# A change to a kernel

A Trainium2 kernel in Tile for eight cores. Each change is traced through the code before it is run; then its result is given, and at the end why.

## The inputs

From the reference program:

~~~python
D_MODEL = 2048
BATCH = 1
SEQ = 256
DEPTH = 2
N_DIFF_HEADS = 4
DIFF_HEAD_DIM = 128
DIFF_V_DIM = 2 * DIFF_HEAD_DIM
N_DIFF_MAPS = 2 * N_DIFF_HEADS
Q_BLOCK = 128
N_RET_HEADS = 4
RET_KEY_DIM = 256
RET_V_DIM = 256
RET_CHUNK = 128
ROPE_BASE = 10000.0
NUM_BUCKETS = 32
MAX_DISTANCE = 128
POOL_WINDOWS = (2, 4, 8, 16)
N_POOL_GROUPS = 4
POOL_GROUP_DIM = D_MODEL // N_POOL_GROUPS
D_FF = 5632
CONV_WIDTH = 3
EPS = 1e-6
NEG_INF = -1e30
DIFF_QK_WIDTH = N_DIFF_HEADS * 2 * DIFF_HEAD_DIM
DIFF_V_WIDTH = N_DIFF_HEADS * DIFF_V_DIM
RET_QK_WIDTH = N_RET_HEADS * RET_KEY_DIM
RET_V_WIDTH = N_RET_HEADS * RET_V_DIM
IN_SPLITS = (DIFF_QK_WIDTH, DIFF_QK_WIDTH, DIFF_V_WIDTH,
             RET_QK_WIDTH, RET_QK_WIDTH, RET_V_WIDTH, RET_V_WIDTH)
IN_WIDTH = sum(IN_SPLITS)
MIX_WIDTH = DIFF_V_WIDTH + RET_V_WIDTH
N_PAR_LAYERS = (DEPTH + 1) // 2
N_POOL_LAYERS = DEPTH // 2
kernel_name = "hybrid_diffattn_retention_pool_convffn"
_drawn_inputs = setup_float32
def setup_float32(seed: int = 0) -> dict:
    key = jax.random.key(0)
    ks = jax.random.split(key, 20)
    f32 = jnp.float32
    nrm = lambda k, shape, s: jax.random.normal(k, shape, f32) * s
    return {
        "x": nrm(ks[0], (BATCH, SEQ, D_MODEL), 1.0),
        "rel_bias": nrm(ks[1], (NUM_BUCKETS, N_DIFF_MAPS), 0.5),
        "mix_norm": 1.0 + nrm(ks[2], (DEPTH, D_MODEL), 0.02),
        "ffn_norm": 1.0 + nrm(ks[3], (DEPTH, D_MODEL), 0.02),
        "final_norm": 1.0 + nrm(ks[4], (D_MODEL,), 0.02),
        "w_in": nrm(ks[5], (N_PAR_LAYERS, D_MODEL, IN_WIDTH), D_MODEL ** -0.5),
        "w_out": nrm(ks[6], (N_PAR_LAYERS, MIX_WIDTH, D_MODEL), MIX_WIDTH ** -0.5),
        "lam_q1": nrm(ks[7], (N_PAR_LAYERS, DIFF_HEAD_DIM), 0.1),
        "lam_k1": nrm(ks[8], (N_PAR_LAYERS, DIFF_HEAD_DIM), 0.1),
        "lam_q2": nrm(ks[9], (N_PAR_LAYERS, DIFF_HEAD_DIM), 0.1),
        "lam_k2": nrm(ks[10], (N_PAR_LAYERS, DIFF_HEAD_DIM), 0.1),
        "diff_subln": 1.0 + nrm(ks[11], (N_PAR_LAYERS, DIFF_V_DIM), 0.02),
        "pool_w": nrm(ks[12], (N_POOL_LAYERS, N_POOL_GROUPS, POOL_GROUP_DIM, POOL_GROUP_DIM), POOL_GROUP_DIM ** -0.5),
        "pool_scale": 1.0 + nrm(ks[13], (N_POOL_LAYERS, D_MODEL), 0.02),
        "w_up": nrm(ks[14], (DEPTH, D_MODEL, 2 * D_FF), D_MODEL ** -0.5),
        "conv_w": nrm(ks[15], (DEPTH, CONV_WIDTH, 2 * D_FF), CONV_WIDTH ** -0.5),
        "conv_b": nrm(ks[16], (DEPTH, 2 * D_FF), 0.01),
        "w_down": nrm(ks[17], (DEPTH, D_FF, D_MODEL), D_FF ** -0.5),
    }
def setup_float32(seed=0):
    import zlib
    import numpy as np
    out = dict(_drawn_inputs(seed))
    spreads = {}
    factors = {'ffn_norm': 3.319,
     'final_norm': 2.865,
     'lam_k1': 3.146,
     'lam_q2': 3.07,
     'diff_subln': 5.341,
     'pool_scale': 4.934,
     'conv_b': 6.905}
    for name, (base, spread) in spreads.items():
        noise = np.random.default_rng([zlib.crc32(name.encode()), seed]).standard_normal(out[name].shape)
        drawn = base * np.exp(spread * noise) if base else spread * noise
        out[name] = __import__('jax').numpy.asarray(drawn.astype(out[name].dtype))
    for name, factor in factors.items():
        out[name] = (out[name] * factor).astype(out[name].dtype)
    return out
def setup_inputs():
    return {k: jnp.asarray(v).astype(jnp.bfloat16) for k, v in setup_float32(0).items()}
~~~

## The kernel

This version passes the check below.

~~~python
import math
import ml_dtypes
import numpy as np
import concourse.bass as bass
import concourse.tile as tile
from concourse import mybir
C8 = ("core_a", "core_b", "hbm")
GROUPS = [list(range(8))]
BF = mybir.dt.bfloat16
F32 = mybir.dt.float32
ALU = mybir.AluOpType
ACT = mybir.ActivationFunctionType
AX = mybir.AxisListType
ET = mybir.EngineType
D = 2048
KB = 16
FPC = 704
DFF = 5632
EPS = 1e-6
LAM_INIT = 0.8 - 0.6 * math.exp(-0.3 * 0)
WINDOWS = (2, 4, 8, 16)
def input_shard_spec():
    return {
        "rel_bias": (None, ("core_b", "hbm")),
        "w_out": (None, None, C8),
        "w_down": (None, None, C8),
        "pool_w": (None, ("core_a", "core_b"), None, "hbm"),
        "pool_scale": (None, C8),
        "ffn_norm": (None, C8),
        "final_norm": (C8,),
    }
def _bf(a):
    return np.ascontiguousarray(np.asarray(a, np.float32).astype(ml_dtypes.bfloat16))
def _bucket(dist):
    if dist < 16:
        return dist
    large = 16 + int(np.float32(np.log(np.float32(dist / 16.0))) / np.float32(math.log(8.0)) * np.float32(16))
    return min(large, 31)
def _consts():
    tok = np.arange(128)
    ident = np.eye(128)
    flip = np.eye(128)[::-1]
    cb = np.concatenate([ident, flip], axis=1)
    pb = np.zeros((128, 4, 3, 128))
    for g, w in enumerate(WINDOWS):
        for half in range(2):
            t = np.arange(128) + 128 * half
            cnt = np.minimum(t + 1.0, float(w))
            src = np.arange(128)[:, None] + 128 * half
            m = ((src <= t[None, :]) & (src > t[None, :] - w)) / cnt[None, :]
            m = m - (src == t[None, :])
            pb[:, g, half, :] = m
            if half == 1:
                srcp = np.arange(128)[:, None]
                pb[:, g, 2, :] = ((srcp > t[None, :] - w)) / cnt[None, :]
    oh = np.zeros((32, 384))
    mask = np.zeros((2, 384))
    for t in range(384):
        dist = 255 - t
        if dist >= 0:
            oh[_bucket(dist), t] = 1.0
        else:
            mask[:, t] = -1e30
    pos = np.arange(256, dtype=np.float32)
    inv = (1.0 / (np.float32(10000.0) ** np.linspace(0.0, 1.0, 128, dtype=np.float32))).astype(np.float32)
    ang = (inv[:, None] * pos[None, :]).astype(np.float32)
    rope = np.concatenate([np.cos(ang), np.sin(ang)], axis=1).astype(np.float32)
    dec = np.zeros((128, 8, 2, 128), np.float64)
    j = np.arange(128)[:, None]
    i = np.arange(128)[None, :]
    for c in range(8):
        lg = math.log(1.0 - 2.0 ** (-5.0 - (c % 4)))
        dec[:, c, 0, :] = np.where(i >= j, np.exp(np.maximum(i - j, 0) * lg), 0.0) / 16.0
        dec[:, c, 1, :] = np.exp((128 + i - j) * lg) / 16.0
    return dict(cb=_bf(cb), pb=_bf(pb.reshape(128, -1)), oh=_bf(oh), mask=mask.astype(np.float32),
                rope=rope, dec=dec.reshape(128, -1).astype(np.float32))
def kernel(tc: tile.TileContext, ins: dict, outs: list) -> None:
    nc = tc.nc
    pid = nc.partition_id()
    C = {k: nc.inline_tensor(v, name="cst_" + k) for k, v in _consts().items()}
    with (
        tc.sbuf_pool(name="wp", bufs=1) as wp,
        tc.sbuf_pool(name="cp", bufs=1) as cp,
        tc.sbuf_pool(name="ap", bufs=1) as ap,
        tc.psum_pool(name="ps", bufs=1) as ps,
        tc.tile_pool(name="dram", bufs=1, space=bass.MemoryType.DRAM) as dp,
    ):
        with tc.manual_schedule():
            _emit(tc, nc, pid, C, ins, outs, wp, cp, ap, ps, dp)
def _emit(tc, nc, pid, C, ins, outs, wp, cp, ap, ps, dp):
    V, A, G, PE, SP = nc.vector, nc.scalar, nc.gpsimd, nc.tensor, nc.sync
    early = tc.sbuf_pool(name="ep", bufs=1)
    ep = early.__enter__()
    turn = [0]
    def acc(name, shape=(128, 512), dt=F32):
        turn[0] += 1
        return ps.tile(list(shape), dt, name=name, tag=f"acc{turn[0] % 4}", bufs=1)
    def ups(name):
        return ps.tile([128, 2, 256], F32, name=name, tag="u", bufs=2)
    def tps(name, shape=(128, 512), dt=F32):
        return ps.tile(list(shape), dt, name=name, tag="t", bufs=2)
    xb = [[ap.tile([128, 8, 258], BF, name=f"x{t}_{i}") for i in range(2)] for t in range(2)]
    CUT = (0, 3, 5, 6)
    ra = [[ap.tile([128, 8, (CUT[i + 1] - CUT[i]) * 128], BF, name=f"ra{t}_{i}") for i in range(3)] for t in range(2)]
    wd0 = [wp.tile([128, n, 256], BF, name=f"wd0_{q}") for q, n in enumerate((20, 20, 8))]
    x0 = [wd0[0][:, 8 * t:8 * t + 8, :].rearrange("p a b -> p (a b)") for t in range(2)]
    junk = [wd0[1][:, 4 * i:4 * i + 4, :].rearrange("p a b -> p (a b)") for i in range(2)]
    shared = [b for p in xb + ra for b in p]
    ctx = tc.collective(replica_groups=GROUPS, shared_outs=[b[:] for b in shared], sems=23)
    cx = ctx.__enter__()
    sem = list(cx.sems)
    plan = [3, 5, 8, 10, 0, 0, 2, 1, 3, 0, 0, 5, 7, 11, 0]
    rest = []
    def exch(buf, src, by):
        s = sem.pop(0)
        inc = cx.remote_dma_broadcast_einops(buf, src, remote_sem=s, repeat="R p f -> S p R f")
        cx.wait_inc(s, inc, acquire=[buf])
        n = plan.pop(0) if plan else 0
        if n:
            hold.append(by)
        for f in rest[:n]:
            f()
        del rest[:n]
    wis = [wp.tile([128, 4 * 1408], BF, name=f"wi{q}", tag="wa", bufs=8) for q in range(4)]
    tails = [w[:, 5120:5632] for w in wis]
    wzt = cp.tile([128, 512], BF, name="wzt")
    wz = wzt[:]
    V.memset(wz, 0.0)
    scr = [wd0[2][0:8].rearrange("p a b -> p (a b)"), wd0[1][0:32, 8:12, :].rearrange("p a b -> p (a b)")]
    loads, hold = [], []
    mhalf = cp.tile([128, 1], F32, name="mhalf")
    V.memset(mhalf[:], -0.5)
    def wload(out, in_, ahead=800000):
        d = SP.dma_start(out=out, in_=in_)
        if hold:
            tc.add_manual_dep(d.ins, hold.pop().ins.name,
                              mybir.DependencyInfo(mybir.DependencyClass.Sync, mybir.DependencyReason.DATA),
                              reason="behind an exchange")
        size = 2
        for n in out.shape:
            size *= n
        held = 0
        for prev, n in reversed(loads):
            if held >= ahead:
                tc.add_manual_dep(d.ins, prev.ins.name,
                                  mybir.DependencyInfo(mybir.DependencyClass.Sync, mybir.DependencyReason.DATA),
                                  reason="limits the loads queued ahead of an exchange")
                break
            held += n
        loads.append((d, size))
        return d
    def load_x(t, a, b, eng=SP):
        for c in range(a, b):
            eng.dma_start(out=x0[t][:, c * 1024:(c + 1) * 1024],
                         in_=ins["x"][0, t * 128:(t + 1) * 128, c * 1024:(c + 1) * 1024])
    cb = cp.tile([128, 256], BF, name="cb")
    gn0 = ep.tile([18, 128], BF, name="gn0")
    load_x(0, 0, 2)
    A.dma_start(out=cb[:], in_=C["cb"][:, :])
    A.dma_start(out=gn0[0:16, :], in_=ins["mix_norm"][0, :].rearrange("(k d) -> k d", d=128))
    A.dma_start(out=gn0[16:18, :], in_=ins["diff_subln"][0, :].rearrange("(k d) -> k d", d=128))
    ident, flip = cb[:, 0:128], cb[:, 128:256]
    tl = cp.tile([128, 1], F32, name="tl")
    A.activation(tl[:], mhalf[:], ACT.Exp)
    oh = scr[1][0:32, 0:384]
    A.dma_start(out=oh, in_=C["oh"][:, :])
    rb = ep.tile([32, 2], BF, name="rb")
    A.dma_start(out=rb[:], in_=ins["rel_bias"][:, :])
    f2 = [ep.tile([128, 2, 256], F32, name=f"f2{t}") for t in range(2)]
    mk = f2[1][0:2].rearrange("p a b -> p (a b)")[:, 0:384]
    A.dma_start(out=mk, in_=C["mask"][:, :])
    cw = scr[0][0:8, 0:1408]
    lamv = tails[1][0:1, :].rearrange("p (a b) -> p a b", a=4)
    for n, nm in enumerate(("lam_q1", "lam_k1", "lam_q2", "lam_k2")):
        G.dma_start(out=lamv[:, n, :], in_=ins[nm][0:1, :])
    rope = ep.tile([128, 2, 256], F32, name="rope")
    xo2 = cp.tile([128, 2, 256], BF, name="xo2")
    xo = [xo2[:, t, :] for t in range(2)]
    gt = cp.tile([128, 5, 256], BF, name="gt")
    dec = ep.tile([128, 2, 128], F32, name="dec")
    def load_small():
        A.dma_start(out=dec[:], in_=C["dec"][:, bass.ds(pid * 256, 256)].rearrange("p (s t) -> p s t", s=2))
        for src, r0, r1 in ((ins["conv_w"][:, :, :].rearrange("l t f -> (l t) f"), 0, 6), (ins["conv_b"][:, :], 6, 8)):
            A.dma_start(out=cw[r0:r1, :].rearrange("r (s f) -> r s f", s=2), in_=src.rearrange("r (s f) -> r s f", s=2)[:, :, bass.ds(pid * FPC, FPC)])
    grow = wd0[1][0:1, 12:17, :]
    for n, src in enumerate((ins["ffn_norm"][0:1, :], ins["mix_norm"][1:2, bass.ds(pid * 256, 256)], ins["ffn_norm"][1:2, :],
                             ins["final_norm"][:].rearrange("(a d) -> a d", a=1), ins["pool_scale"][0:1, :])):
        G.dma_start(out=grow[:, n, :], in_=src)
    def gains(a, b):
        p = ps.tile([128, b - a, 256], F32, name=f"gain{a}", tag="u", bufs=2)
        PE.matmul(p[:], ones_bf[0:1, :], grow[:, a:b, :], start=True, stop=True)
        A.activation(gt[:, a:b, :], p[:], ACT.Copy)
    wi, wo = [], []
    for q in range(4):
        w = wis[q]
        v = w[:, 0:4096].rearrange("p (k s c) -> p k s c", k=4, s=4)
        for k in range(4):
            src = ins["w_in"][0, (4 * q + k) * 128:(4 * q + k + 1) * 128, :].rearrange("p (s c) -> p s c", c=1024)
            src = src[:, bass.ds((pid // 4) * 3, 4), bass.ds((pid % 4) * 256, 256)]
            SP.dma_start(out=v[:, k], in_=src)
            if (q, k) in ((0, 2), (1, 0)):
                load_x(1, q, q + 1)
        wi.append(v)
        wo.append(w[:, 4096:5120].rearrange("p (k c) -> p k c", k=4))
    SP.dma_start(out=rope[:], in_=C["rope"][:, :].rearrange("p (s t) -> p s t", s=2))
    ones = cp.tile([128, 128], F32, name="ones")
    V.memset(ones[:], 1.0)
    ones_bf = cp.tile([128, 128], BF, name="ones_bf")
    V.memset(ones_bf[:], 1.0)
    warm = ups("warm")
    for i in range(5):
        PE.matmul(warm[:].rearrange("p a b -> p (a b)"), wz[:, 0:128], wz, start=True, stop=True)
    def mul_g(eng, out, in_, g, n):
        if eng is V:
            V.tensor_tensor(out=out, in0=in_, in1=g.unsqueeze(2).to_broadcast([128, g.shape[1], n]), op=ALU.mult)
        else:
            for k in range(g.shape[1]):
                A.activation(out[:, k, :], in_[:, k, :], ACT.Copy, scale=g[:, k:k + 1])
    def rstd_col(name, parts, eps, p=128):
        r = cp.tile([128, 1], F32, name=name + "_r")
        s = parts[0]
        if len(parts) == 2:
            s = cp.tile([128, 1], F32, name=name + "_s")
            V.tensor_scalar(out=s[:], in0=parts[0], scalar1=parts[1], scalar2=eps, op0=ALU.add, op1=ALU.add)
            s = s[:]
        G.tensor_tensor(out=r[:], in0=s, in1=mhalf[:], op=ALU.pow)
        return r
    RB = {}
    def row_rstd(l, t, x):
        name = f"rs{l}{t}"
        s2 = cp.tile([128, 2], F32, name=name + "_ss")
        ja, jv = junk
        V.scalar_tensor_tensor(out=jv, in0=x[:, 1024:2048], scalar=1.0 / D, in1=x[:, 1024:2048], op0=ALU.mult, op1=ALU.mult, accum_out=s2[:, 1:2])
        A.activation(ja, x[:, 0:1024], ACT.Square, scale=D ** -0.5, accum_out=s2[:, 0:1])
        r = rstd_col(name, [s2[:, 0:1], s2[:, 1:2]], EPS)
        dg = ep.tile([128, 128], F32, name=name + "_dg", tag="dg", bufs=2)
        V.tensor_scalar(out=dg[:], in0=ident, scalar1=r[:], scalar2=None, op0=ALU.mult)
        return r, dg
    def row_bcast(l, t, dg):
        if l not in RB:
            RB[l] = ep.tile([128, 256], F32, name=f"RB{l}")
        p = tps(f"rbp{l}{t}", (128, 128))
        PE.matmul(p[:, :], ones[:], dg[:], start=True, stop=True)
        A.activation(RB[l][:, t * 128:(t + 1) * 128], p[:], ACT.Copy)
    hT = {}
    def transpose_in(l, t, x, g, q, eng, pool):
        if l not in hT:
            hT[l] = [ap.tile([128, 4, 256], BF, name=f"hT{l}_{i}", tag=f"hT{i}", bufs=2) for i in range(4)]
        tp = pool(f"tr{l}{t}{q}")
        for k in range(4):
            kb = 4 * q + k
            PE.transpose(tp[:, k, :], x[:, kb * 128:(kb + 1) * 128], ident)
        mul_g(eng, hT[l][q][:, :, t * 128:(t + 1) * 128], tp[:], g[:, 4 * q:4 * q + 4], 128)
    def tp_t(name):
        return tps(name, (128, 4, 128), BF)
    def tp_u(name):
        return ps.tile([128, 4, 128], BF, name=name, tag="u", bufs=2)
    def tp_a(name):
        return acc(name, (128, 4, 128), BF)
    gps = tps("gps", (128, 18), BF)
    PE.transpose(gps[:, :], gn0[:, :], ident[0:18, 0:18])
    gcol = cp.tile([128, 18], F32, name="gcol")
    V.tensor_copy(gcol[:], gps[:, :])
    g_mix0, g_sub = gcol[:, 0:16], gcol[:, 16:18]
    for q in range(4):
        transpose_in(-1, 0, x0[0], g_mix0, q, V if q < 3 else A, tp_t if q < 2 else tp_u)
    PA = [acc(f"PA{i}") for i in range(2)]
    PB = [acc(f"PB{i}") for i in range(2)]
    pqk, pgv = {}, {}
    for t, P in enumerate((PA, PB)):
        pqk[t] = P[0][:].rearrange("p (s m c) -> p s m c", s=2, m=2)
        pgv[t] = P[1][:]
    def proj(t, kb, parts=(0, 1)):
        w = wi[kb // 4][:, kb % 4]
        h = hT[-1][kb // 4][:, kb % 4, t * 128:(t + 1) * 128]
        st, sp = kb == 0, kb == 15
        if 0 in parts:
            for s in range(2):
                for m in range(2):
                    PE.matmul(pqk[t][:, s, m, :], w[:, s, m * 128:(m + 1) * 128], h, start=st and s == 0 and m == 0, stop=sp, skip_group_check=True)
        if 1 in parts:
            for m in range(2):
                PE.matmul(pgv[t][:, m * 128:(m + 1) * 128], w[:, 3, m * 128:(m + 1) * 128], h, start=st and m == 0, stop=sp, skip_group_check=True)
            PE.matmul(pgv[t][:, 256:512], h, w[:, 2, :], start=False, stop=sp, skip_group_check=True)
    nlam = cp.tile([128, 1], F32, name="nlam")
    def lambda_col():
        lj = cp.tile([1, 128], F32, name="lj")
        ls = cp.tile([1, 5], F32, name="ls")
        for n in range(2):
            V.scalar_tensor_tensor(out=lj[:], in0=lamv[:, 2 * n, :], scalar=1.0, in1=lamv[:, 2 * n + 1, :], op0=ALU.mult, op1=ALU.mult, accum_out=ls[:, n:n + 1])
        A.activation(ls[:, 2:4], ls[:, 0:2], ACT.Exp)
        V.tensor_scalar(out=ls[:, 4:5], in0=ls[:, 3:4], scalar1=ls[:, 2:3], scalar2=LAM_INIT, op0=ALU.subtract, op1=ALU.subtract)
        return ls[:, 4:5]
    def lambda_bcast(v):
        p = tps("lamp", (128, 1))
        PE.matmul(p[:, :], ones[0:1, :], v, start=True, stop=True)
        V.tensor_copy(nlam[:], p[:, :])
    bd = [None]
    def bias_row():
        bps = ps.tile([2, 384], F32, name="bps", tag="t", bufs=2)
        PE.matmul(bps[:, :], rb[:, :], oh, start=True, stop=True)
        bv = scr[1][0:2, 512:896]
        V.tensor_tensor(out=bv, in0=bps[:, :], in1=mk, op=ALU.add)
        bd[0] = dp.tile([2, 384], BF, name="bd")
        A.dma_start(out=bd[0][:], in_=bv)
    rx = [None, None]
    dgx = [None, None]
    for kb in range(16):
        proj(0, kb)
        if kb == 3:
            bias_row()
            nl = lambda_col()
        if kb == 2:
            rx[0], dgx[0] = row_rstd(-1, 0, x0[0])
        if kb == 5:
            row_bcast(-1, 0, dgx[0])
        if 6 <= kb <= 9:
            transpose_in(-1, 1, x0[1], g_mix0, kb - 6, V if kb % 2 == 0 else A, tp_t)
        if kb == 12:
            lambda_bcast(nl)
        if kb == 10:
            rx[1], dgx[1] = row_rstd(-1, 1, x0[1])
        if kb == 13:
            load_small()
            for c in range(2):
                G.tensor_copy(out=xo2[:, c, :], in_=x0[c][:, bass.ds(pid * 256, 256)])
        if kb == 3:
            gains(0, 2)
        if 9 <= kb <= 11:
            proj(1, kb - 9)
    TB = tails[2].rearrange("p (a b) -> p a b", a=2)
    bda = bd[0][:]
    SP.dma_start(out=TB, in_=bass.AP(bda.tensor, bda.offset, [[1, 128], [384, 2], [1, 256]]))
    wu, wd = [], []
    def up_tiles(l):
        tiles = [wp.tile([128, 4 * 1408], BF, name=f"wu{l}_{q}", tag="wa", bufs=8) for q in range(4)]
        tiles = [w[:].rearrange("p (k c) -> p k c", k=4) for w in tiles]
        wu.append(tiles)
    def load_up(l, a=0, b=20, ahead=800000):
        pieces = [(q, p) for p in ((768, 384, DFF), (0, 384, 0), (1152, 256, DFF + 384), (384, 320, 384), (704, 64, DFF + 640)) for q in range(4)]
        for q, (dst, n, off) in pieces[a:b]:
            src = ins["w_up"][l, q * 512:(q + 1) * 512, :].rearrange("(k p) c -> p k c", p=128)
            wload(wu[l][q][:, :, dst:dst + n], src[:, :, bass.ds(pid * FPC + off, n)], ahead)
    def down_tiles(l):
        if l == 0:
            wd.append([wd0[0][:], wd0[1][:], wd0[2][:, 0:4, :]])
        else:
            tiles = [wp.tile([128, 4 * 1408], BF, name=f"wd{l}_{q}", tag="wa", bufs=8) for q in range(3)]
            wd.append([w[:, 0:n * 256].rearrange("p (k c) -> p k c", k=n) for w, n in zip(tiles, (20, 20, 4))])
    def load_down(l, a=0, b=9):
        src = ins["w_down"][l, :, :]
        for r in range(a, b):
            if r < 8:
                wload(wd[l][r // 4][:, r % 4 * 5:r % 4 * 5 + 5, :], src[r * FPC:r * FPC + 640, :].rearrange("(k p) c -> p k c", p=128))
            else:
                for b in range(2):
                    wload(wd[l][2][b * 64:b * 64 + 64, :, :], src.rearrange("(a b q) c -> b q a c", b=2, q=FPC)[b, 640:704])
    up_tiles(0)
    for n in range(4):
        wload(wo[n], ins["w_out"][0, n * 512:(n + 1) * 512, :].rearrange("(k p) c -> p k c", p=128))
    load_up(0, 0, 3)
    down_tiles(0)
    pw = wp.tile([128, 4, 256], BF, name="pw")
    pb = cp.tile([128, 3, 128], BF, name="pb")
    wload(pb[:], C["pb"][:, bass.ds((pid // 2) * 384, 384)].rearrange("p (s t) -> p s t", s=3))
    def load_pool():
        wload(pw[:], ins["pool_w"][0, 0, :, :].rearrange("(k p) c -> p k c", p=128))
    load_pool()
    rest += [lambda k=k: load_up(0, k, k + 1) for k in range(3, 20)]
    rest += [lambda k=k: load_down(0, k, k + 1) for k in range(9)] + [lambda: (up_tiles(1), load_up(1, 0, 1))]
    rest += [lambda k=k: load_up(1, k, k + 1) for k in range(1, 20)] + [lambda k=k: load_down(1, k, k + 1) for k in range(9)]
    RBx = RB[-1]
    mT = [ep.tile([128, 2, 128], BF, name=f"mT{t}") for t in range(2)]
    kq = [[ep.tile([128, 2, 128], BF, name=f"{n}{t}") for t in range(2)] for n in "kq"]
    vv = [ep.tile([128, 256], BF, name=f"vv{t}") for t in range(2)]
    am = ep.tile([128, 256], BF, name="am")
    at = [ep.tile([128, 2, 128], BF, name=f"at{t}") for t in range(2)]
    sq = ep.tile([128, 2, 128], BF, name="sq")
    tm = ep.tile([128, 2, 128], F32, name="tm")
    dgo = ep.tile([128, 128], F32, name="dgo")
    cl = [cp.tile([128, 8], F32, name=f"cl{t}") for t in range(2)]
    def sl(t):
        return slice(t * 128, (t + 1) * 128)
    pos = [6]
    def pb_(n):
        for i in range(pos[0], pos[0] + n):
            proj(1, i // 2, (i % 2,))
        pos[0] += n
    def rb_(t):
        return RBx[:, sl(t)].unsqueeze(1).to_broadcast([128, 2, 128])
    fills = {}
    def fill(t):
        if fills.get(t):
            fills[t].pop(0)()
    def idle(n):
        w = ups(f"idle{turn[0]}")
        turn[0] += 1
        for i in range(n):
            PE.matmul(w[:].rearrange("p a b -> p (a b)"), wz[:, 0:128], wz, start=True, stop=True)
    def out_scaled(t, mp, factor, scale, silu=None):
        c = cl[t]
        A.activation(sq[:], mp[:], ACT.Square, scale=scale)
        if silu:
            silu()
        fill(t)
        m2 = tps(f"m2{t}", (128, 1))
        for m in range(2):
            PE.matmul(m2[:, :], sq[:, m, :], ones_bf[:, 0:1], start=m == 0, stop=m == 1)
        V.tensor_scalar(out=c[:, 6:7], in0=m2[:, :], scalar1=c[:, 2:3], scalar2=None, op0=ALU.add)
        G.tensor_tensor(out=c[:, 7:8], in0=c[:, 6:7], in1=mhalf[:], op=ALU.pow)
        V.tensor_tensor(out=tm[:], in0=mp[:], in1=factor, op=ALU.mult)
    robs = {}
    def rob_diag(t):
        V.tensor_scalar(out=dgo[:], in0=ident, scalar1=cl[t][:, 7:8], scalar2=None, op0=ALU.mult)
    def out_rstd(t):
        if t == 0:
            rob_diag(0)
        robs[t] = tps(f"rob{t}", (128, 128))
        PE.matmul(robs[t][:, :], ones[:], dgo[:], start=True, stop=True)
    def mixed_out(t):
        by = V.tensor_tensor(out=mT[t][:], in0=tm[:], in1=robs[t][:, :].unsqueeze(1).to_broadcast([128, 2, 128]), op=ALU.mult)
        exch(xb[t][1][:, :, 0:256], mT[t][:].rearrange("p a b -> p (a b)"), by)
    def d_heads(t):
        V.tensor_tensor(out=kq[0][t][:], in0=pqk[t][:, 1], in1=rb_(t), op=ALU.mult)
        V.scalar_tensor_tensor(out=kq[1][t][:], in0=pqk[t][:, 0], scalar=128.0 ** -0.5, in1=rb_(t), op0=ALU.mult, op1=ALU.mult)
        A.activation(vv[t][:], pgv[t][:, 256:512], ACT.Copy, scale=rx[t][:])
    def d_scores(t):
        n = 128 * (t + 1)
        sp_ = ups(f"sp{t}")
        for m in range(2):
            PE.matmul(sp_[:, m, 0:n], flip, TB[:, m, 256 - n:256], start=True, stop=False, skip_group_check=True)
            for j in range(t + 1):
                PE.matmul(sp_[:, m, sl(j)], kq[1][t][:, m, :], kq[0][j][:, m, :], start=False, stop=True, skip_group_check=True)
        V.tensor_reduce(out=cl[t][:, 0:2], in_=sp_[:, :, 0:n], axis=AX.X, op=ALU.max, negate=True)
        for m in (1, 0):
            A.activation(f2[t][:, m, 0:n], sp_[:, m, 0:n], ACT.Exp, bias=cl[t][:, m:m + 1], accum_out=cl[t][:, 4 + m:5 + m])
        if t == 1:
            A.activation(tl[:], mhalf[:], ACT.Silu)
        c = cl[t]
        V.reciprocal(c[:, 3:4], c[:, 5:6])
        V.scalar_tensor_tensor(out=c[:, 3:4], in0=c[:, 4:5], scalar=c[:, 3:4], in1=nlam[:], op0=ALU.mult, op1=ALU.mult)
        V.scalar_tensor_tensor(out=am[:, 0:n], in0=f2[t][:, 1, 0:n], scalar=c[:, 3:4], in1=f2[t][:, 0, 0:n], op0=ALU.mult, op1=ALU.add)
        V.tensor_scalar(out=c[:, 2:3], in0=c[:, 4:5], scalar1=c[:, 4:5], scalar2=EPS / (1.0 - LAM_INIT) ** 2, op0=ALU.mult, op1=ALU.mult)
        fill(t)
    def d_rest(t):
        atp = tps(f"atp{t}", (128, 2, 128), BF)
        for j in range(t + 1):
            PE.transpose(atp[:, j, :], am[:, sl(j)], ident)
        fill(t)
        V.tensor_copy(at[t][:, 0:t + 1, :], atp[:, 0:t + 1, :])
        mp = tps(f"dmp{t}", (128, 2, 128))
        for m in range(2):
            for j in range(t + 1):
                PE.matmul(mp[:, m, :], vv[j][:, m * 128:(m + 1) * 128], at[t][:, j, :], start=j == 0, stop=j == t)
        out_scaled(t, mp, g_sub.unsqueeze(2).to_broadcast([128, 2, 128]), 1.0 / (16.0 * (1.0 - LAM_INIT)))
        fill(t)
    def r_heads(t):
        cr = rope[:, :, sl(t)]
        mc, ms = f2[t][:, :, 0:128], f2[t][:, :, 128:256]
        for s, dst in ((1, kq[0][t]), (0, kq[1][t])):
            V.tensor_tensor(out=mc, in0=pqk[t][:, s], in1=cr[:, 0:1, :].to_broadcast([128, 2, 128]), op=ALU.mult)
            V.tensor_tensor(out=ms, in0=pqk[t][:, s], in1=cr[:, 1:2, :].to_broadcast([128, 2, 128]), op=ALU.mult)
            G.tensor_tensor(out=dst[:, 0, :], in0=mc[:, 0, :], in1=ms[:, 1, :], op=ALU.subtract)
            V.tensor_tensor(out=dst[:, 1, :], in0=mc[:, 1, :], in1=ms[:, 0, :], op=ALU.add)
        c = cl[t]
        V.tensor_scalar(out=c[:, 0:1], in0=rx[t][:], scalar1=rx[t][:], scalar2=None, op0=ALU.mult)
        V.reciprocal(c[:, 1:2], c[:, 0:1])
        V.tensor_scalar(out=c[:, 2:3], in0=c[:, 1:2], scalar1=EPS, scalar2=None, op0=ALU.mult)
        A.activation(vv[t][:], pgv[t][:, 256:512], ACT.Copy, scale=c[:, 0:1])
    def r_gate(t):
        mc, ms = f2[t][:, :, 0:128], f2[t][:, :, 128:256]
        V.tensor_tensor(out=mc, in0=pgv[t][:, 0:256].rearrange("p (m c) -> p m c", m=2), in1=rb_(t), op=ALU.mult)
        return lambda: A.activation(ms, mc, ACT.Silu)
    def r_scores(t):
        sp_ = ups(f"rsp{t}")
        for s in range(t + 1):
            for m in range(2):
                PE.matmul(sp_[:, s, 0:128], kq[0][t - s][:, m, :], kq[1][t][:, m, :], start=m == 0, stop=m == 1)
        fill(t)
        V.tensor_tensor(out=at[t][:, 0:t + 1, :], in0=sp_[:, 0:t + 1, 0:128], in1=dec[:, 0:t + 1, :], op=ALU.mult)
    def r_rest(t, silu):
        fill(t)
        mp = tps(f"rmp{t}", (128, 2, 128))
        for m in range(2):
            for s in range(t + 1):
                PE.matmul(mp[:, m, :], vv[t - s][:, m * 128:(m + 1) * 128], at[t][:, s, :], start=s == 0, stop=s == t)
        out_scaled(t, mp, f2[t][:, :, 128:256], 1.0 / 16.0, silu)
        fill(t)
    def publish(name, t, base, g, buf, square=None):
        xn = cp.tile([128, 256], F32, name=f"xo_{name}{t}", tag=f"xn{t}", bufs=2)
        V.tensor_tensor(out=xn[:], in0=base, in1=xo[t], op=ALU.add)
        s = cp.tile([128, 258], BF, name=f"sx_{name}{t}", tag="sx", bufs=2)
        j = cp.tile([128, 256], BF, name=f"sj_{name}{t}", tag="sj", bufs=1)
        ms = s[:, 256:258].bitcast(F32)
        if square is V:
            V.scalar_tensor_tensor(out=j[:], in0=xn[:], scalar=1.0 / D, in1=xn[:], op0=ALU.mult, op1=ALU.mult, accum_out=ms)
        else:
            A.activation(j[:], xn[:], ACT.Square, scale=D ** -0.5, accum_out=ms)
        by = V.tensor_tensor(out=s[:, 0:256], in0=xn[:], in1=gt[:, g, :], op=ALU.mult)
        xo[t] = xn[:]
        exch(buf[:].bitcast(F32), s[:].bitcast(F32), by)
    def rows_rstd(name, buf):
        s = cp.tile([128, 1], F32, name=name + "_t")
        j = cp.tile([128, 8, 1], F32, name=name + "_j")
        V.scalar_tensor_tensor(out=j[:], in0=buf[:, :, 256:258].bitcast(F32), scalar=EPS / 8, in1=ones[:, 0:8].unsqueeze(2), op0=ALU.add, op1=ALU.mult, accum_out=s[:])
        return rstd_col(name, [s[:]], EPS)
    def bank(name, n, shape=(128, 512), dt=F32):
        return ps.tile(list(shape), dt, name=name, tag=f"acc{n}", bufs=1)
    def out_mm(t, p=None):
        p = p or bank(f"o{t}", (1, 0)[t], (128, 256))
        for k in range(16):
            PE.matmul(p[:, :], xb[t][1][:, k // 2, (k % 2) * 128:(k % 2 + 1) * 128], wo[k // 4][:, k % 4, :], start=k == 0, stop=k == 15)
        return p
    def arms(d, r):
        with tc.If(pid < 4) as cmp:
            d()
        with cmp.Else():
            r()
    nrm = cp.tile([128, 11], F32, name="nrm")
    dgt = [cp.tile([128, 128], BF, name=f"dgb{t}") for t in range(2)]
    hts = [[ap.tile([128, 4, 256], BF, name=f"hT{l}_{i}", tag=f"hT{i}", bufs=2) for i in range(4)] for l in range(2)]
    hT[0], hT[1] = hts
    def norm(l, t, buf):
        V.scalar_tensor_tensor(out=nrm[:, 3:11].unsqueeze(2), in0=buf[:, :, 256:258].bitcast(F32), scalar=EPS / 8, in1=ones[:, 0:8].unsqueeze(2), op0=ALU.add, op1=ALU.mult, accum_out=nrm[:, 0:1])
        G.tensor_tensor(out=nrm[:, 1:2], in0=nrm[:, 0:1], in1=mhalf[:], op=ALU.pow)
    def norm_diag(l, t):
        V.tensor_scalar(out=dgt[t][:], in0=ident, scalar1=nrm[:, 1:2], scalar2=None, op0=ALU.mult)
    def norm_T(l, t, buf):
        for q in range(4):
            name = f"tr{l}{t}{q}"
            n = ((2, 3, None, 0) if (l, t) == (0, 0) else (None, None, 1, 2) if (l, t) == (1, 1) else (None, None, (3, 0)[t], 2))[q]
            tp = tps(name, (128, 4, 128)) if n is None else bank(name, n, (128, 4, 128))
            for k in range(4):
                kb = 4 * q + k
                PE.matmul(tp[:, k, :], buf[:, kb // 2, (kb % 2) * 128:(kb % 2 + 1) * 128], dgt[t][:], start=True, stop=True)
            dst = hT[l][q][:, :, t * 128:(t + 1) * 128]
            if q % 2 == 0:
                A.activation(dst, tp[:], ACT.Copy)
            else:
                V.tensor_copy(dst, tp[:])
    cc = cp.tile([128, 11, 8], F32, name="cc")
    def conv_cols():
        cps = tps("cps", (128, 11, 8), BF)
        for b in range(11):
            if b == 5:
                PE.transpose(cps[0:64, b, :], cw[:, 640:704], ident[0:8, 0:8])
                PE.transpose(cps[64:128, b, :], cw[:, 1344:1408], ident[0:8, 0:8])
            else:
                c = b * 128 if b < 5 else 704 + (b - 6) * 128
                PE.transpose(cps[:, b, :], cw[:, c:c + 128], ident[0:8, 0:8])
        A.activation(cc[:], cps[:], ACT.Copy)
    def d_first():
        pos[0] = 6
        fills[0] = [lambda n=n: pb_(n) for n in (8, 2, 2, 5)]
        d_heads(0)
        pb_(3)
        d_scores(0)
        d_rest(0)
    def r_first():
        pos[0] = 6
        fills[0] = [lambda n=n: pb_(n) for n in (1, 1, 2, 5)]
        A.activation(tl[:], mhalf[:], ACT.Silu)
        r_heads(0)
        pb_(11)
        r_scores(0)
        r_rest(0, r_gate(0))
        A.activation(tl[:], mhalf[:], ACT.Exp)
    actb = [ap.tile([128, 6, 128], BF, name=f"act{i}") for i in range(2)]
    arms(d_first, r_first)
    out_rstd(0)
    mixed_out(0)
    row_bcast(-1, 1, dgx[1])
    for part in (0, 1):
        for kb in range(13, 16):
            proj(1, kb, (part,))
    o0 = bank("o0", 1, (128, 256))
    def d_heads_out():
        d_heads(1)
        d_scores(1)
        out_mm(0, o0)
    def r_heads_out():
        r_heads(1)
        A.activation(tl[:], mhalf[:], ACT.Silu)
        out_mm(0, o0)
    arms(d_heads_out, r_heads_out)
    publish("a", 0, o0[:, :], 0, xb[0][0], V)
    def d_second():
        fills[1] = [lambda: (conv_cols(), idle(2)), lambda: idle(2), lambda: idle(3)]
        d_rest(1)
    def r_second():
        fills[1] = [lambda: conv_cols(), lambda: idle(2), lambda: idle(2), lambda: idle(3)]
        r_scores(1)
        r_rest(1, r_gate(1))
    arms(d_second, r_second)
    norm(0, 0, xb[0][0])
    def up_mm(l, t, j, g):
        lo, n = (0, 128) if t == 0 else (126, 130)
        b = j + 6 * g
        name = f"u{l}{t}{j}{g}"
        if g or j == 5:
            u = bank(name, (3, 3, 0, 1)[2 * l + t] if j == 5 else 1 + j % 2, (128, 256))
        else:
            u = ps.tile([128, 256], F32, name=name, tag="u", bufs=2)
        for kb in range(16):
            PE.matmul(u[:, 0:n], wu[l][kb // 4][:, kb % 4, b * 128:(b + 1) * 128],
                      hT[l][kb // 4][:, kb % 4, lo:lo + n], start=kb == 0, stop=kb == 15)
        return u
    gains(2, 4)
    gains(4, 5)
    for k in range(4):
        G.tensor_tensor(out=pw[:, k, :], in0=pw[:, k, :], in1=gt[:, 4, :], op=ALU.mult)
    rob_diag(1)
    norm_diag(0, 0)
    norm_T(0, 0, xb[0][0])
    out_rstd(1)
    mixed_out(1)
    def conv(l, t, j, g, u):
        h = 0 if t == 0 else 2
        b = j + 6 * g
        y = ap.tile([128, 128], F32, name=f"y{l}{t}{j}{g}", tag=f"y{g}", bufs=3)
        A.activation(y[:], u[:, h:h + 128], ACT.Identity, bias=cc[:, b, 6 + l:7 + l], scale=cc[:, b, l * 3 + 2:l * 3 + 3])
        def tap(d):
            a = d if t == 0 else 0
            V.scalar_tensor_tensor(out=y[:, a:128], in0=u[:, h + a - d:h + 128 - d], scalar=cc[:, b, l * 3 + 2 - d:l * 3 + 3 - d],
                                   in1=y[:, a:128], op0=ALU.mult, op1=ALU.add)
        return y, tap
    def up_pair(l, t, j, mid=(), pe=()):
        if j < 5:
            u = up_mm(l, t, j, 1)
            for f in mid:
                f()
            yg, gtap = conv(l, t, j, 1, u)
            gtap(1)
        u = up_mm(l, t, j, 0)
        for f in pe:
            f()
        y, tap = conv(l, t, j, 0, u)
        tap(1)
        if j < 5:
            gtap(2)
            A.activation(yg[:], yg[:], ACT.Silu)
        tap(2)
        act = actb[t]
        if j < 5:
            by = (G if j in (0, 1, 3) else V).tensor_tensor(out=act[:, j, :], in0=yg[:], in1=y[:], op=ALU.mult)
        else:
            sgt = ap.tile([128, 128], F32, name=f"sg{l}{t}{j}", tag="y1", bufs=3)
            A.activation(sgt[0:64, :], y[64:128, :], ACT.Silu)
            if late5:
                late5.pop()()
            for h in range(2):
                by = V.tensor_tensor(out=act[h * 64:h * 64 + 64, 5, :], in0=sgt[0:64, :], in1=y[0:64, :], op=ALU.mult)
        for i in range(3):
            if j + 1 == CUT[i + 1]:
                exch(ra[t][i][:], act[:, CUT[i]:CUT[i + 1], :].rearrange("p a b -> p (a b)"), by)
    late5 = []
    def up_half(l, t, pe, post, done=0, mid={}):
        for j in range(done, 6):
            up_pair(l, t, j, mid.get(j, ()), pe.get(j, ()))
            for f in post.get(j, ()):
                f()
    held1 = {}
    def out_1():
        held1["p"] = out_mm(1)
    up_half(0, 0, {1: [out_1], 3: [lambda: norm_diag(0, 1)]},
            {1: [lambda: publish("a", 1, held1["p"][:, :], 0, xb[1][0])], 2: [lambda: norm(0, 1, xb[1][0])]},
            0, {4: [lambda: norm_T(0, 1, xb[1][0])]})
    early.__exit__(None, None, None)
    late = tc.sbuf_pool(name="lp", bufs=1, reuse_waits="tile")
    lp = late.__enter__()
    dn = {}
    def down(l, t, i, a=0, b=8):
        if i == 0 and a == 0:
            dn[l, t] = bank(f"dn{l}{t}", (3, 0)[t], (128, 256))
        for r in range(a, b):
            for j in range(CUT[i], CUT[i + 1]):
                k = j - CUT[i]
                if j < 5:
                    PE.matmul(dn[l, t][:, :], ra[t][i][:, r, k * 128:(k + 1) * 128], wd[l][r // 4][:, r % 4 * 5 + j, :], start=i == 0 and r == 0 and k == 0, stop=False)
                elif r % 2:
                    PE.matmul(dn[l, t][:, :], ra[t][i][:, r - 1, :], wd[l][2][:, r // 2, :], start=False, stop=r == 7)
    def pair_up(t):
        p = ra[t][2][64:128].rearrange("p (a b) c -> p a b c", b=2)
        V.tensor_copy(p[:, :, 0, :], p[:, :, 1, :])
    hp, pT = {}, {}
    def pool_norm(t):
        r = rows_rstd(f"ph{t}", xb[t][1])
        hp[t] = lp.tile([128, 2, 256], BF, name=f"hp{t}"), r
    def pool_h(t):
        h, r = hp[t]
        hp[t] = h
        V.tensor_scalar(out=h[:], in0=xb[t][1][:, bass.ds((pid // 2) * 2, 2), 0:256], scalar1=r[:], scalar2=None, op0=ALU.mult)
    def pool_mix(t):
        pp = tps(f"pp{t}", (128, 4, 128))
        for k in range(4):
            for j in range(t + 1):
                PE.matmul(pp[:, k, :], hp[j][:, k // 2, (k % 2) * 128:(k % 2 + 1) * 128], pb[:, 2 if j < t else t, :], start=j == 0, stop=j == t)
        pT[t] = lp.tile([128, 4, 128], BF, name=f"pT{t}", tag="pT", bufs=1)
        A.activation(pT[t][:, 0:2, :], pp[:, 0:2, :], ACT.Copy)
        V.tensor_copy(pT[t][:, 2:4, :], pp[:, 2:4, :])
    yps = {}
    def pool_proj(t):
        yps[t] = tps(f"yp{t}", (128, 256))
        for k in range(4):
            PE.matmul(yps[t][:, :], pT[t][:, k, :], pw[:, k, :], start=k == 0, stop=k == 3)
    def pool_out(t):
        publish("p", t, yps[t][:, :], 2, xb[t][0])
    def final(t):
        r = rows_rstd(f"fr{t}", xb[t][1])
        o = lp.tile([128, D], BF, name=f"fo{t}", tag="fo", bufs=1)
        for c in range(2):
            h = slice(c * 1024, (c + 1) * 1024)
            V.tensor_scalar(out=o[:, h].rearrange("p (r c) -> p r c", r=4), in0=xb[t][1][:, c * 4:c * 4 + 4, 0:256], scalar1=r[:], scalar2=None, op0=ALU.mult)
            (A if t and c else SP).dma_start(out=outs[0][0, t * 128:(t + 1) * 128, h], in_=o[:, h])
    def pool_half(l, t, pt, done=0, pe={}, post={}, mid={}):
        a = done + 1
        up_half(l, t, {a: [lambda: pool_h(pt)], a + 1: [lambda: pool_proj(pt), lambda: pool_out(pt)], **pe}, post, done,
                {a: [lambda: pool_norm(pt)], a + 1: [lambda: pool_mix(pt)], **mid})
    for j in range(2):
        up_pair(0, 1, j)
    down(0, 0, 0, 0, 6)
    up_pair(0, 1, 2)
    pair_up(0)
    down(0, 0, 0, 6, 8)
    down(0, 0, 1)
    down(0, 0, 2)
    publish("d", 0, dn[0, 0][:, :], 1, xb[0][1])
    late5.append(lambda: (down(0, 1, 0, 0, 3), pool_proj(0), pool_out(0)))
    up_half(0, 1, {4: [lambda: pool_h(0)], 5: [lambda: pool_mix(0)]}, {}, 3, {4: [lambda: pool_norm(0)]})
    down(0, 1, 0, 3, 8)
    norm(1, 0, xb[0][0])
    down(0, 1, 1)
    norm_diag(1, 0)
    norm_T(1, 0, xb[0][0])
    pair_up(1)
    down(0, 1, 2)
    down_tiles(1)
    publish("d", 1, dn[0, 1][:, :], 1, xb[1][1])
    pool_half(1, 0, 1, 0, {4: [lambda: norm_diag(1, 1)], 5: [lambda: norm_T(1, 1, xb[1][0])]}, {}, {4: [lambda: norm(1, 1, xb[1][0])]})
    for j in range(5):
        up_pair(1, 1, j)
    pair_up(0)
    for i in range(3):
        down(1, 0, i)
    publish("d2", 0, dn[1, 0][:, :], 3, xb[0][1])
    up_pair(1, 1, 5)
    final(0)
    last = [bank(f"dn11_{h}", (0, 2)[h], (128, 128)) for h in range(2)]
    def down_part(i, h):
        c = slice(h * 128, (h + 1) * 128)
        for r in range(8):
            for j in range(CUT[i], CUT[i + 1]):
                k = j - CUT[i]
                if j < 5:
                    PE.matmul(last[h][:, :], ra[1][i][:, r, k * 128:(k + 1) * 128], wd[1][r // 4][:, r % 4 * 5 + j, c], start=i == 0 and r == 0 and k == 0, stop=False)
                elif r % 2:
                    PE.matmul(last[h][:, :], ra[1][i][:, r - 1, :], wd[1][2][:, r // 2, c], start=False, stop=r == 7)
    lms = lp.tile([128, 12], F32, name="lms")
    eighth = lp.tile([128, 8], F32, name="eighth")
    V.memset(eighth[:], 0.125)
    def send_part(h):
        c = slice(h * 128, (h + 1) * 128)
        xn = lp.tile([128, 128], F32, name=f"lx{h}")
        V.tensor_tensor(out=xn[:], in0=last[h][:, :], in1=xo[1][:, c], op=ALU.add)
        sx = lp.tile([128, 130], BF, name=f"ls{h}")
        j = lp.tile([128, 128], BF, name=f"lj{h}")
        A.activation(j[:], xn[:], ACT.Square, scale=D ** -0.5, accum_out=sx[:, 128:130].bitcast(F32))
        by = V.tensor_tensor(out=sx[:, 0:128], in0=xn[:], in1=gt[:, 3, c], op=ALU.mult)
        exch(xb[1][h][:, :, 0:130].bitcast(F32), sx[:].bitcast(F32), by)
    def final_parts():
        parts = [xb[1][h][:, :, 128:130].bitcast(F32) for h in range(2)]
        o8, o1 = lms[:, 0:8].unsqueeze(2), ones[:, 0:8].unsqueeze(2)
        V.scalar_tensor_tensor(out=o8, in0=parts[0], scalar=EPS / 8, in1=eighth[:].unsqueeze(2), op0=ALU.add, op1=ALU.mult, accum_out=lms[:, 8:9])
        V.scalar_tensor_tensor(out=o8, in0=parts[1], scalar=lms[:, 8:9], in1=o1, op0=ALU.add, op1=ALU.mult, accum_out=lms[:, 9:10])
        G.tensor_tensor(out=lms[:, 10:11], in0=lms[:, 9:10], in1=mhalf[:], op=ALU.pow)
        o = lp.tile([128, D], BF, name="fo_last")
        for n, (a, b) in enumerate(((0, 2), (2, 5), (5, 8))):
            for h in range(2):
                V.tensor_scalar(out=o[:, a * 256:b * 256].rearrange("p (r s c) -> p r s c", r=b - a, s=2)[:, :, h, :],
                                in0=xb[1][h][:, a:b, 0:128], scalar1=lms[:, 10:11], scalar2=None, op0=ALU.mult)
            (SP, A, SP)[n].dma_start(out=outs[0][0, 128:256, a * 256:b * 256], in_=o[:, a * 256:b * 256])
    pair_up(1)
    for i, h in ((0, 0), (0, 1), (1, 0), (2, 0)):
        down_part(i, h)
    send_part(0)
    for i in (1, 2):
        down_part(i, 1)
    send_part(1)
    final_parts()
    ctx.__exit__(None, None, None)
    late.__exit__(None, None, None)
~~~

## The check

Each version is built for the chip and then run in the instruction-level simulator with its race detector on. The run must end, and the outputs must be finite and agree with the reference within bounds. A version can fail by a data race, a semaphore race, a deadlock, NaN or inf, wrong values, a read of memory that it has not written, or a refusal by the build. The simulator fills memory that was never written with NaN and refuses most reads of bytes that still belong to an earlier tile. Tile gives a tile its slot at its first write; tiles of one tag take their slots in the order in which the code first writes them, while other ready work may be reordered; a deadlock over slots is found when the kernel is built. The race detector takes semaphore waits and drains, with what follows from them, as order. Queue order serves between TensorE's matmuls and transposes, except in the row-tile case below; on another engine it does not order a compute instruction's write after an earlier compute instruction's read, whatever the distance. It also counts as data races, when nothing orders them, two engines on one PSUM bank and 32-partition quadrant, reads included; two matmuls from different row tiles of one tiling mode into one bank and quadrant; and two Pool instructions in which different Q7 cores both read or both write the same 16 partitions, the cores being counted from each operand's start partition. A wait on an engine's compute instruction covers its earlier compute instructions. Most reads of SBUF or PSUM bytes last written under another tensor's name are refused, padding included.

## Change 1, to the kernel above

~~~diff
--- before.py
+++ after.py
@@ -597,8 +597,8 @@
         lo, n = (0, 128) if t == 0 else (126, 130)
         b = j + 6 * g
         name = f"u{l}{t}{j}{g}"
-        if g or j == 5:
-            u = bank(name, (3, 3, 0, 1)[2 * l + t] if j == 5 else 1 + j % 2, (128, 256))
+        if j == 5 or g != (j == 0):
+            u = bank(name, (3, 3, 0, 1)[2 * l + t] if j == 5 else 2 - j % 2, (128, 256))
         else:
             u = ps.tile([128, 256], F32, name=name, tag="u", bufs=2)
         for kb in range(16):
@@ -681,7 +681,7 @@
                     PE.matmul(dn[l, t][:, :], ra[t][i][:, r - 1, :], wd[l][2][:, r // 2, :], start=False, stop=r == 7)
     def pair_up(t):
         p = ra[t][2][64:128].rearrange("p (a b) c -> p a b c", b=2)
-        V.tensor_copy(p[:, :, 0, :], p[:, :, 1, :])
+        (G if t else V).tensor_copy(out=p[:, :, 0, :], in_=p[:, :, 1, :])
     hp, pT = {}, {}
     def pool_norm(t):
         r = rows_rstd(f"ph{t}", xb[t][1])
~~~

### Trace

1. The diff, hunk by hunk.
   - `up_mm`: which accumulators go to `acc1`/`acc2` and which to tag `u`. The condition becomes `j == 5 or g != (j == 0)` and the bank becomes `2 - j % 2`. The j=5 banks are untouched. Shapes stay (128, 256) F32, at most one 2 KiB bank.
   - `pair_up(t)`: for t=1 the in-place copy in `ra[1][2][64:128]` moves from VectorE to GpSimd.

2. The new table for `up_mm`.
   - j=0: g=1 gives `1 != True`, false, so tag `u`. g=0 gives `0 != True`, true, so bank 2-0 = 2.
   - j=1..4: `(j == 0)` is False, so g=1 takes the bank and g=0 takes `u`. The g=1 banks are 1, 2, 1, 2.
   - j=5: only g=0 is called, because of `if j < 5`, and the bank is unchanged.
   - Formerly the g=1 banks for j=0..4 were 1, 2, 1, 2, 1. So j=4 moves from `acc1` to `acc2`. PSUM still holds 4 acc + 2 u + 2 t = 8 banks.

3. First trip, `up_half(0, 0, ...)`, j=0. Is `acc2` free for u0000? Its earlier holder is tr000 from `norm_T(0, 0, ...)`, whose q list is (2, 3, None, 0); it is read by `A.activation(dst, tp[:], ACT.Copy)` before this point. The g=1 tile takes one of two `u` slots, whose earlier users (gains, idle, scores) have all had their readers issued. Closed.

4. Trips j=1..3. At j=1, u0011 takes `acc1`, whose last holder o0 was read by `publish("a", 0, o0[:, :], ...)`. The `pe` entry `out_1` takes bank `(1, 0)[1]` = 0, last held by tr003 and already read. At j=2, u0021 takes `acc2` after u0000's `tap(2)`. At j=3, u0031 takes `acc1` after u0011's `gtap(2)`. In each case the last reader stands earlier in the code. Closed.

5. Trip j=4, with `mid` = `{4: [lambda: norm_T(0, 1, xb[1][0])]}`. The order in `up_pair` is `u = up_mm(l, t, j, 1)`, then `for f in mid: f()`, then `yg, gtap = conv(l, t, j, 1, u)`. Which banks does the norm_T inside take? For (l, t) = (0, 1) the list is `(None, None, (3, 0)[t], 2)`, so q=2 takes bank 0 and q=3 takes bank 2. But u0041 has just been written to bank 2 and none of its readers has been issued: the Identity activation in `conv`, `gtap(1)` and `gtap(2)` all come after norm_T. Tag `acc2` has `bufs=1`.

6. Can tr013 get its slot? Its first matmul needs u0041 released, so `gtap(2)` must be finished. On VectorE the code issues `V.tensor_copy(dst, tp[:])` for q=3 (odd q) before `gtap(1)` and `gtap(2)`. That copy waits for the tr013 matmuls, and the matmuls wait for the `gtap` calls queued behind the copy. On TensorE too, tr013 stands ahead of the g=0 matmuls. With emission in written order, as `with tc.manual_schedule():` indicates, this is a cycle: matmul → release of u0041 → gtap → copy → matmul.

7. Could reordering dissolve it? By data alone, `gtap(1)` and `gtap(2)` of u0041 need nothing from tr013, so a scheduler free to move them ahead of the copy would escape. The whole `_emit` runs under `manual_schedule`, however, and the hand interleaving of `mid`, `pe` and `fill` relies on the written order. The implementation of `manual_schedule` is not printed, which leaves some doubt.

8. Other tiles alive over a `mid`. `pool_half(1, 0, 1, ...)` runs `pool_norm` and `norm`, which use no PSUM, and `pool_mix`, which uses tag `t`. `up_half(0, 1, ...)` has only `pool_norm` at 4. norm_T(1, 1) uses banks 1 and 2, but as a `pe` entry at j=5, when u1041 in `acc2` has had its `gtap(2)` and u1050 sits in bank 0. norm_T(1, 0) runs between halves, after all the taps. `last` takes banks 0 and 2 after `up_pair(1, 1, 5)`. All closed; only j=4 of half (0, 0) collides.

9. `pair_up(1)` on GpSimd. Is the operand legal? `ra` is SBUF bf16 and GpSimd reads and writes SBUF; the copy keeps partitions 64-127 on both sides, so every Q7 core stays on its own partitions. Source rows r odd and destination rows r even are disjoint. The bytes come from the exchange acquired by `cx.wait_inc(s, inc, acquire=[buf])`. The readers, `ra[t][i][:, r - 1, :]` in `down` and `down_part`, are matmuls for which Tile sets the cross-engine wait. The next remote write into `ra[1][2]` follows peers receiving `publish("d", 1, ...)`, which depends on those matmuls and so on the copy. Closed.

10. Weighing. The GpSimd copy is sound, and the bank rotation is sound except at j=4 of half (0, 0). There u0041 holds the single `acc2` slot while tr013 asks for it before u0041's readers are issued. Tile guards the slot, so a clobber or bank race is not the form this takes; a slot deadlock is expected, found at build time.

Verdict before the run: it deadlocks (chance of passing: 6 in 100).

### Result

The version deadlocked.

~~~text
concourse.bass_interp.DeadlockException: Deadlock detected!
Tile tr013_1192 (needed by I-1193, InstMatmult from kernel.py::535) is waiting for a slot of tag 'acc2' of pool 'ps' (bufs=1); all of that tag's slots are held by u0041_1157.
If the tiles on a line above must be live at the same time, raise bufs= for their tag or give some of them another tag.
Core 0, ins I-1194, InstMatmult from kernel.py::535 deadlocked waiting for instruction I-1193, InstMatmult from kernel.py::535 to start in instruction I-1194
Core 0, ins I-1195, InstMatmult from kernel.py::535 deadlocked waiting for instruction I-1194, InstMatmult from kernel.py::535 to start in instruction I-1195
Core 0, ins I-1197, InstTensorCopy from kernel.py::540 deadlocked waiting for instruction I-1194, InstMatmult from kernel.py::535 to complete in instruction I-1197
Core 0, ins I-1197, InstTensorCopy from kernel.py::540 deadlocked waiting for instruction I-1196, InstMatmult from kernel.py::535 to complete in instruction I-1197
Core 0, ins I-1197, InstTensorCopy from kernel.py::540 deadlocked waiting for instruction I-1195, InstMatmult 
~~~

## Trying a fix

Steps 5 and 6 found it: tr013, first needed by I-1193, waits for tag 'acc2', whose one slot u0041 holds. Bank 1 is free once u0031's `gtap(2)` is done. The patch also orders `pair_up(1)`, whose Pool cores are counted from partition 64, behind earlier Pool work.

~~~diff
--- before.py
+++ after.py
@@ -525,9 +525,9 @@
         G.tensor_tensor(out=nrm[:, 1:2], in0=nrm[:, 0:1], in1=mhalf[:], op=ALU.pow)
     def norm_diag(l, t):
-        V.tensor_scalar(out=dgt[t][:], in0=ident, scalar1=nrm[:, 1:2], scalar2=None, op0=ALU.mult)
+        return V.tensor_scalar(out=dgt[t][:], in0=ident, scalar1=nrm[:, 1:2], scalar2=None, op0=ALU.mult)
     def norm_T(l, t, buf):
         for q in range(4):
             name = f"tr{l}{t}{q}"
-            n = ((2, 3, None, 0) if (l, t) == (0, 0) else (None, None, 1, 2) if (l, t) == (1, 1) else (None, None, (3, 0)[t], 2))[q]
+            n = ((2, 3, None, 0) if (l, t) == (0, 0) else (None, None, 1, 2) if (l, t) == (1, 1) else (None, None, (3, 0)[t], 2 - t))[q]
             tp = tps(name, (128, 4, 128)) if n is None else bank(name, n, (128, 4, 128))
             for k in range(4):
@@ -680,7 +680,11 @@
                 elif r % 2:
                     PE.matmul(dn[l, t][:, :], ra[t][i][:, r - 1, :], wd[l][2][:, r // 2, :], start=False, stop=r == 7)
-    def pair_up(t):
+    def pair_up(t, after=None):
         p = ra[t][2][64:128].rearrange("p (a b) c -> p a b c", b=2)
-        (G if t else V).tensor_copy(out=p[:, :, 0, :], in_=p[:, :, 1, :])
+        d = (G if t else V).tensor_copy(out=p[:, :, 0, :], in_=p[:, :, 1, :])
+        if after is not None:
+            tc.add_manual_dep(d.ins, after.ins.name,
+                              mybir.DependencyInfo(mybir.DependencyClass.Sync, mybir.DependencyReason.DATA),
+                              reason="behind the earlier Pool work")
     hp, pT = {}, {}
     def pool_norm(t):
@@ -711,6 +715,7 @@
         for c in range(2):
             h = slice(c * 1024, (c + 1) * 1024)
-            V.tensor_scalar(out=o[:, h].rearrange("p (r c) -> p r c", r=4), in0=xb[t][1][:, c * 4:c * 4 + 4, 0:256], scalar1=r[:], scalar2=None, op0=ALU.mult)
+            by = V.tensor_scalar(out=o[:, h].rearrange("p (r c) -> p r c", r=4), in0=xb[t][1][:, c * 4:c * 4 + 4, 0:256], scalar1=r[:], scalar2=None, op0=ALU.mult)
             (A if t and c else SP).dma_start(out=outs[0][0, t * 128:(t + 1) * 128, h], in_=o[:, h])
+        return by
     def pool_half(l, t, pt, done=0, pe={}, post={}, mid={}):
         a = done + 1
@@ -731,7 +736,7 @@
     norm(1, 0, xb[0][0])
     down(0, 1, 1)
-    norm_diag(1, 0)
+    after = norm_diag(1, 0)
     norm_T(1, 0, xb[0][0])
-    pair_up(1)
+    pair_up(1, after)
     down(0, 1, 2)
     down_tiles(1)
@@ -745,5 +750,5 @@
     publish("d2", 0, dn[1, 0][:, :], 3, xb[0][1])
     up_pair(1, 1, 5)
-    final(0)
+    after = final(0)
     last = [bank(f"dn11_{h}", (0, 2)[h], (128, 128)) for h in range(2)]
     def down_part(i, h):
@@ -780,5 +785,5 @@
                                 in0=xb[1][h][:, a:b, 0:128], scalar1=lms[:, 10:11], scalar2=None, op0=ALU.mult)
             (SP, A, SP)[n].dma_start(out=outs[0][0, 128:256, a * 256:b * 256], in_=o[:, a * 256:b * 256])
-    pair_up(1)
+    pair_up(1, after)
     for i, h in ((0, 0), (0, 1), (1, 0), (2, 0)):
         down_part(i, h)
~~~

At j=4, u0031's readers precede tr013 in `acc1`, so the slot cycle is gone; tr103 keeps `acc2`. The Pool copy uses cores 0 to 3 where 128-partition work uses 4 to 7. Its wait for a VectorE reader of the last `pow` orders both, and later Pool work follows through the down matmuls. The risks are an unseen Pool pair elsewhere and the handling of the manual dependency. Chance of passing: 84 in 100.

The patched version passed the check.

The run confirms that the slot cycle is gone; the patched version was not run on a chip. The bank edit cures that fault and keeps both hunks of the change. The manual dependencies make each copy wait for a VectorE instruction that it reads nothing from. Their ground is the check's rule on different Q7 cores that both read or both write the same 16 partitions. No run shows that they were needed to pass. Another place to mend is u0041's bank in `up_mm`.

## Why change 1 failed

A tile of a tag with `bufs=1` may be first written only when the tag's earlier tile has been released. That a tile takes its slot at its first write comes from the check's text; that the release waits for every access is Tile's rule. Before the change `1 + j % 2` put the g=1 accumulator of j=4 on bank 1, while bank 2 held that of j=3, whose readers all stand before `norm_T(0, 1, xb[1][0])`.

On a chip. The build stops while the instructions are being ordered, so no program exists and nothing reaches a chip.

The trace in hindsight. The forecast was right for the right cause. Step 5 decided it, and step 6 closed the cycle. Step 7 rested on how `manual_schedule` orders work, which is not printed; the result settles that no reordering dissolved the cycle here. Step 9 is wrong to conclude that "every Q7 core stays on its own partitions", and step 10 rests on it when it calls the GpSimd copy sound. A Pool instruction that starts at partition 64 counts its cores from there, so cores 0 to 3 serve partitions that cores 4 to 7 serve in the 128-partition `pow`. This is not what stopped the build. The patched version orders the copy behind that work and passes; its run does not tell whether the order was needed.

To carry over. When accumulator tiles are moved among PSUM tags with `bufs=1`, list every tile written between the moved tile's first write and its last reader, callbacks such as `mid` included. One that takes the same tag has to wait for the moved tile's last reader, and that is a deadlock when any reader of the moved tile waits in turn, through data or an engine's queue, for that tile's first write.
